# A change to a kernel

A Trainium2 kernel in Tile. Each change is traced through the code before it is run; then its result is given, and at the end why.

## The inputs

From the reference program:

~~~python
D_MODEL = 1024
BATCH = 1
SEQ = 1024
DEPTH = 1
PLE_DIM = 256
MLA_HEADS = 8
QK_NOPE = 64
QK_ROPE = 32
V_HEAD = 64
Q_LORA = 384
KV_LORA = 256
ROPE_THETA = 10000.0
Q_BLOCK = 128
SSM_WIDTH = 512
SSM_GROUP = 16
SSM_GROUPS = SSM_WIDTH // SSM_GROUP
SSM_STATE = 64
DT_MIN = 1e-3
DT_MAX = 1e-1
D_FF = 2816
LN_EPS = 1e-5
RMS_EPS = 1e-6
ALPHA = (2.0 * DEPTH) ** 0.25
BETA = (8.0 * DEPTH) ** -0.25
MLA_WIDTH = MLA_HEADS * V_HEAD
SPLIT_POINTS = (Q_LORA,
                Q_LORA + KV_LORA,
                Q_LORA + KV_LORA + QK_ROPE,
                Q_LORA + KV_LORA + QK_ROPE + SSM_WIDTH,
                Q_LORA + KV_LORA + QK_ROPE + SSM_WIDTH + D_MODEL)
IN_COLS = Q_LORA + KV_LORA + QK_ROPE + SSM_WIDTH + 2 * D_MODEL
kernel_name = "hybrid_mla_s5_macaron_deepnorm_encoder"
_first_inputs = setup_inputs
_narrow_inputs = setup_inputs
~~~

The reference program's inputs, by name, type and shape:

~~~text
x: float32 [1, 1024, 1024]
p: float32 [1, 1, 1024, 256]
ffn1_w1: float32 [1, 1024, 2816]
ffn1_w3: float32 [1, 1024, 2816]
ffn1_w2: float32 [1, 2816, 1024]
ln1_g: float32 [1, 1024]
ln1_b: float32 [1, 1024]
w_in: float32 [1, 1024, 3232]
q_norm_g: float32 [1, 384]
kv_norm_g: float32 [1, 256]
w_uq: float32 [1, 384, 8, 96]
w_uk: float32 [1, 256, 8, 64]
w_uv: float32 [1, 256, 8, 64]
w_o_attn: float32 [1, 512, 1024]
ssm_lam_re_f: float32 [1, 32, 64]
ssm_lam_im_f: float32 [1, 32, 64]
ssm_log_dt_f: float32 [1, 32]
ssm_b_re_f: float32 [1, 32, 64, 16]
ssm_b_im_f: float32 [1, 32, 64, 16]
ssm_c_re_f: float32 [1, 32, 16, 64]
ssm_c_im_f: float32 [1, 32, 16, 64]
ssm_lam_re_b: float32 [1, 32, 64]
ssm_lam_im_b: float32 [1, 32, 64]
ssm_log_dt_b: float32 [1, 32]
ssm_b_re_b: float32 [1, 32, 64, 16]
ssm_b_im_b: float32 [1, 32, 64, 16]
ssm_c_re_b: float32 [1, 32, 16, 64]
ssm_c_im_b: float32 [1, 32, 16, 64]
ssm_d: float32 [1, 32, 16]
w_glu: float32 [1, 512, 512]
w_o_ssm: float32 [1, 512, 1024]
w_out: float32 [1, 1024, 1024]
ln2_g: float32 [1, 1024]
ln2_b: float32 [1, 1024]
ffn2_w1: float32 [1, 1024, 2816]
ffn2_w3: float32 [1, 1024, 2816]
ffn2_w2: float32 [1, 2816, 1024]
ln3_g: float32 [1, 1024]
ln3_b: float32 [1, 1024]
ple_w_proj: float32 [1, 256, 1024]
ple_w_gate: float32 [1, 1024, 1024]
ln4_g: float32 [1, 1024]
ln4_b: float32 [1, 1024]
~~~

## The kernel

This version passes the check below. Parts that the changes do not touch are left out, as marked.

~~~python
from contextlib import ExitStack
from itertools import chain
import concourse.bass as bass
from concourse import mybir
from concourse.masks import make_identity
from concourse._compat import with_exitstack
F32 = mybir.dt.float32
F32R = mybir.dt.float32r
BF16 = mybir.dt.bfloat16
I32 = mybir.dt.int32
AF = mybir.ActivationFunctionType
ALU = mybir.AluOpType
AX = mybir.AxisListType
PSUM = bass.MemoryType.PSUM
DRAM = bass.MemoryType.DRAM
ALPHA = 2.0 ** 0.25
LN_EPS = 1e-5
RMS_EPS = 1e-6
D = 1024
NF = 22
HEADS = 8
SCALE = 96.0 ** -0.5
CH = 3
HB = 3
RAW = 4
NP = NF // 2
DUOS = [(p, min(2, NP - p)) for p in range(0, NP, 2)]
@with_exitstack
def layer_kernel(ctx, tc, A):
    nc = tc.nc
    enter = ctx.enter_context
    V, S, G, PE = nc.vector, nc.scalar, nc.gpsimd, nc.tensor
    cst = enter(tc.tile_pool(name="cst", bufs=1))
    wts = enter(tc.tile_pool(name="wts", bufs=3))
    xts = enter(tc.tile_pool(name="xts", bufs=4))
    sml = enter(tc.tile_pool(name="sml", bufs=4))
    dram = enter(tc.tile_pool(name="dram", bufs=1, space=DRAM))
    pup = enter(tc.tile_pool(name="pup", bufs=2, space=PSUM))
    pdn = enter(tc.tile_pool(name="pdn", bufs=4, space=PSUM))
    idt = cst.tile([128, 128], F32, name="idt")
    make_identity(nc, idt)
    def split(src, hi, lo):
        a = S.activation(hi, src, AF.Copy)
        return a, V.tensor_tensor(out=lo, in0=src, in1=hi.bitcast(F32), op=ALU.subtract)
    def load_raw(src, n=1024, note=None):
        raw = wts.tile([128, n], F32, tag="raw", bufs=RAW, name="raw")
        dma = nc.sync.dma_start(raw, src)
        if note is not None:
            note.append(dma)
        return raw
    def wload(src, tag="u", pool=None, bufs=None, n=1024):
        pool = pool or wts
        raw = load_raw(src, n)
        hi = pool.tile([128, n], F32R, tag=tag if tag == "v" else tag + "h", bufs=bufs, name="whi")
        lo = pool.tile([128, n], F32R, tag=tag if tag == "v" else tag + "l", bufs=bufs, name="wlo")
        split(raw, hi, lo)
        return hi, lo
    def mm3(out, pairs):
        n, last = 0, 3 * len(pairs) - 1
        for (ah, al), (bh, bl) in pairs:
            for a, b in ((ah, bh), (ah, bl), (al, bh)):
                PE.matmul(out, lhsT=a, rhs=b, start=(n == 0), stop=(n == last))
                n += 1
    def xtiles():
        hi = [xts.tile([128, 8, 512], F32R, tag="x", name="xhi") for _ in range(2)]
        lo = [xts.tile([128, 8, 512], F32R, tag="x", name="xlo") for _ in range(2)]
        return hi, lo
    def up(ps, w, xT, h):
        wh, wl = w
        mm3(ps, [((wh[:, k * 128:k * 128 + 128], wl[:, k * 128:k * 128 + 128]),
                  (xT[0][h][:, k, :], xT[1][h][:, k, :])) for k in range(8)])
    def up_pair(ps, ws, xT, h):
        for k in range(8):
            ks = slice(k * 128, k * 128 + 128)
            for p, (wh, wl) in zip(ps, ws):
                for i, (a, b) in enumerate(((wh, xT[0]), (wh, xT[1]), (wl, xT[0]))):
                    PE.matmul(p, lhsT=a[:, ks], rhs=b[h][:, k, :],
                              start=(k == 0 and i == 0), stop=(k == 7 and i == 2))
    def ln_params(t, g, b):
        for i, src in enumerate((g, b)):
            nc.sync.dma_start(t[:, i, :], src.to_broadcast([128, D]))
        return t[:, 0, :], t[:, 1, :]
    def layer_norm(a, sums, gt, bt, pool, out=None):
        nm, sq, v, y, rs = [sml.tile([128, 1], F32, tag=f"ln{i}", name=f"ln{i}") for i in range(5)]
        V.tensor_scalar(out=nm, in0=sums[:, 0:1], scalar1=sums[:, 1:2], scalar2=-1.0 / D,
                        op0=ALU.add, op1=ALU.mult)
        scratch = pool.tile([128, 1024], BF16, tag="s", bufs=2, name="scr")
        S.activation(scratch, a, AF.Square, bias=nm, accum_out=sq)
        V.tensor_scalar(out=v, in0=sq, scalar1=1.0 / D, scalar2=LN_EPS, op0=ALU.mult, op1=ALU.add)
        S.activation(sq, v, AF.Sqrt)
        V.reciprocal(y, sq)
        V.tensor_tensor(out=sq, in0=y, in1=y, op=ALU.mult)
        V.tensor_tensor(out=sq, in0=sq, in1=v, op=ALU.mult)
        V.tensor_scalar(out=sq, in0=sq, scalar1=-0.5, scalar2=1.5, op0=ALU.mult, op1=ALU.add)
        V.tensor_tensor(out=rs, in0=y, in1=sq, op=ALU.mult)
        cs = [slice(0, 1024)] if out is None else [slice(c, c + 512) for c in (0, 512)]
        for c in cs:
            V.scalar_tensor_tensor(out=a[:, c], in0=a[:, c], scalar=nm, in1=gt[:, c], op0=ALU.add, op1=ALU.mult)
        for c in cs:
            V.scalar_tensor_tensor(out=a[:, c], in0=a[:, c], scalar=rs, in1=bt[:, c], op0=ALU.mult, op1=ALU.add)
            if out is not None:
                nc.sync.dma_start(out[:, c], a[:, c])
    def transpose_in(a, j, xT, late):
        hi, lo = xT
        h, c = divmod(j, 4)
        cs = slice(c * 128, c * 128 + 128)
        n = 4 if late else 8
        for k0 in range(0, 8, n):
            t = (pdn if late else pup).tile([128, n * 128], F32, tag="dn" if late else "up", name="tln")
            for k in range(n):
                PE.transpose(t[:, k * 128:k * 128 + 128], a[:, (k0 + k) * 128:(k0 + k) * 128 + 128], idt)
            split(t.rearrange("p (k n) -> p k n", k=n), hi[h][:, k0:k0 + n, cs], lo[h][:, k0:k0 + n, cs])
    def blocks_of(xa, tb, tc_, td):
        a, b = slice(0, 4), slice(4, 8)
        return {1: [t[:, a, :] for t in xa], 2: [t[:, b, :] for t in xa],
                6: [t[:, a, :] for t in tb], 5: [t[:, b, :] for t in tb],
                7: [t[:, a, :] for t in tc_], 3: [t[:, b, :] for t in tc_],
                4: [td[:, a, :], td[:, b, :]]}
    def turned(srcs):
        t = pup.tile([128, 512 * len(srcs)], F32, tag="up", name="tln")
        for i, src in enumerate(srcs):
            for k in range(4):
                PE.transpose(t[:, i * 512 + k * 128:i * 512 + k * 128 + 128], src[:, k * 128:k * 128 + 128], idt)
        return t.rearrange("p (k n) -> p k n", n=128)
    def transpose_blocks(a, j, X):
        (xa, _, tc_, td), c = X, j % 4
        cs = slice(c * 128, c * 128 + 128)
        t = turned((a[j][:, 0:512], a[j][:, 512:1024]))
        if j < 4:
            split(t, xa[0][:, :, cs], xa[1][:, :, cs])
            return
        split(t[:, 0:4, :], td[:, 0:4, cs], td[:, 4:8, cs])
        split(t[:, 4:8, :], tc_[0][:, 4:8, cs], tc_[1][:, 4:8, cs])
    def differences(b11, b21, b12, b22):
        V.tensor_tensor(out=b22, in0=b22, in1=b12, op=ALU.subtract)
        V.tensor_tensor(out=b12, in0=b12, in1=b11, op=ALU.subtract)
        V.tensor_tensor(out=b11, in0=b22, in1=b11, op=ALU.add)
        V.tensor_tensor(out=b21, in0=b21, in1=b11, op=ALU.subtract)
    behind_splits = []
    def norm_in(steps, acc, gt, bt, xT, pool, done=None, lag=3, blocks=False):
        ready = []
        def bring(late):
            j = ready.pop(0)
            if blocks:
                transpose_blocks(acc, j, xT)
            else:
                transpose_in(acc[j], j, xT, late)
            if done:
                done(j)
        def finish(n=8):
            while ready and n:
                bring(True)
                n -= 1
        for j, sums in steps:
            with ExitStack() as after:
                for i in behind_splits:
                    after.enter_context(tc.issue_after(i.ins))
                layer_norm(acc[j], sums, gt, bt, pool)
            ready.append(j)
            if len(ready) > lag and ready[0] < 4:
                bring(False)
        return finish
    def down(acc, hs, ws, first, last):
        for j in range(8):
            sums = sml.tile([128, 2], F32, tag="sums", bufs=8, name="sums")
            for n in range(2):
                js, ns = slice(j * 128, j * 128 + 128), slice(n * 512, n * 512 + 512)
                p = pdn.tile([128, 512], F32, tag="dn", name="pd")
                mm3(p, [((h[0][:, js], h[1][:, js]), (w[0][:, ns], w[1][:, ns]))
                        for h, w in zip(hs, ws)])
                a = acc[j][:, ns]
                if first or last:
                    V.scalar_tensor_tensor(out=a, in0=a, scalar=ALPHA if first else 1.0, in1=p,
                                           op0=ALU.mult, op1=ALU.add,
                                           accum_out=sums[:, n:n + 1] if last else None)
                else:
                    V.tensor_tensor(out=a, in0=a, in1=p, op=ALU.add)
            yield j, sums
    def prod(out, a, b, first):
        n = 0
        for k in range(4):
            ks = slice(k * 128, k * 128 + 128)
            for x, y in ((a[0], b[0]), (a[0], b[1]), (a[1], b[0])):
                PE.matmul(out, lhsT=x[:, ks], rhs=y[:, k, :], start=(first and n == 0), stop=(n == 11),
                          skip_group_check=True)
                n += 1
    def slabs_in(src, p):
        return load_raw(src[p]), load_raw(src[p + NP])
    def sums_of(fp, r1, r2, hl=None):
        l, r = slice(0, 512), slice(512, 1024)
        if hl is None:
            hl = [wts.tile([128, 1024], F32R, tag=t, name=n) for t, n in (("uh", "whi"), ("ul", "wlo"))]
            split(r1, *hl)
        c = fp.tile([128, 1024], F32, tag="v", bufs=4, name="c")
        V.tensor_tensor(out=c[:, r], in0=r2[:, l], in1=r2[:, r], op=ALU.add)
        V.tensor_tensor(out=c[:, l], in0=c[:, r], in1=r1[:, l], op=ALU.subtract)
        sh, sl = [wts.tile([128, 1024], F32R, tag=t, name=n) for t, n in (("uh", "shi"), ("ul", "slo"))]
        split(c, sh, sl)
        V.tensor_tensor(out=r2[:, l], in0=r1[:, l], in1=r2[:, l], op=ALU.subtract)
        th, tl = [fp.tile([128, 1024], F32R, tag="v", bufs=4, name=n) for n in ("thi", "tlo")]
        split(r2, th, tl)
        V.tensor_tensor(out=r1[:, l], in0=r1[:, r], in1=c[:, l], op=ALU.subtract)
        f = fp.tile([128, 1024], F32R, tag="v", bufs=4, name="fhl")
# ... lines 204 to 207 left out
    def plain(B, ws, half, row, s):
        u, g = [pdn.tile([128, 512], F32, tag="dn", name=n) for n in ("pu", "pg")]
        for i, b in enumerate(((B[1], B[2]), (B[4], B[3]))[half]):
            for k in range(4):
                ks = slice(i * 512 + k * 128, i * 512 + k * 128 + 128)
                for o, w in zip((u, g), ws):
                    wh, wl = w[row]
                    for m, (x, y) in enumerate(((wh, 0), (wh, 1), (wl, 0))):
                        PE.matmul(o, lhsT=x[:, ks], rhs=b[y][:, k, :], start=(i == 0 and k == 0 and m == 0),
                                  stop=(i == 1 and k == 3 and m == 2), skip_group_check=True)
            yield
        S.activation(s, u, AF.Silu)
        V.scalar_tensor_tensor(out=s, in0=s, scalar=0.5, in1=g, op0=ALU.mult, op1=ALU.mult)
    def ffn_up(fp, X, w1, w3, hd, first):
        l, r = slice(0, 512), slice(512, 1024)
        def big(name):
            return fp.tile([128, 1024], F32, tag="a", bufs=8, name=name)
        def product(A, B, left, right, d21, begun):
            x, z = begun
            y = pup.tile([128, 512], F32, tag="up", name="py")
            S.activation(left[:, l], x, AF.Copy)
            prod(x, A[6], B[6], False)
            V.tensor_tensor(out=left[:, l], in0=left[:, l], in1=z, op=ALU.add)
            S.activation(left[:, r], x, AF.Copy)
            prod(y, A[5], B[5], True)
            S.activation(right[:, r], y, AF.Copy)
            prod(x, A[7], B[7], False)
            V.tensor_tensor(out=right[:, r], in0=right[:, r], in1=x, op=ALU.add)
            prod(y, A[3], B[3], False)
            V.tensor_tensor(out=left[:, r], in0=left[:, r], in1=y, op=ALU.add)
            prod(x, A[4], B[4], False)
            d21(x)
        def banks():
            return [pdn.tile([128, 512], F32, tag="dn", name=n) for n in ("px", "pz")]
        def start(A, B):
            x, z = banks()
            prod(x, A[1], B[1], True)
            prod(z, A[2], B[2], True)
            return x, z
        def finish(p, s1, s2):
            c1, c2 = big("c1"), big("c2")
            V.tensor_tensor(out=c1[:, l], in0=s1[:, r], in1=s2[:, r], op=ALU.add)
            V.tensor_tensor(out=c1[:, r], in0=c1[:, l], in1=s1[:, l], op=ALU.subtract)
            V.tensor_tensor(out=c2[:, l], in0=s1[:, l], in1=s1[:, r], op=ALU.subtract)
            V.tensor_tensor(out=c2[:, r], in0=s2[:, l], in1=c1[:, r], op=ALU.subtract)
            for i, t in ((1, s1[:, l]), (2, s2[:, l]), (4, s2[:, r]), (5, c1[:, l]), (6, c1[:, r]),
                         (7, c2[:, l]), (3, c2[:, r])):
                nc.sync.dma_start(hd[i - 1][p // 2][:, p % 2, :], t)
        s0, ends = first()
        for p in range(1, NP):
            A1 = sums_of(fp, *slabs_in(w1, p))
            begun = start(A1, X)
            if p == 1:
                ends()
                finish(0, *s0)
            s1, s2 = big("s1"), big("s2")
            product(A1, X, s1, s2, lambda x: S.activation(s2[:, l], x, AF.Silu), begun)
# ... lines 265 to 268 left out
            def times(x):
                V.scalar_tensor_tensor(out=s2[:, l], in0=s2[:, l], scalar=0.5, in1=x, op0=ALU.mult, op1=ALU.mult)
            product(A3, X, e1, e2, times, start(A3, X))
            V.scalar_tensor_tensor(out=s1, in0=s1, scalar=0.5, in1=e1, op0=ALU.mult, op1=ALU.mult)
            V.scalar_tensor_tensor(out=s2[:, r], in0=s2[:, r], scalar=0.5, in1=e2[:, r],
                                   op0=ALU.mult, op1=ALU.mult)
            finish(p, s1, s2)
    def ffn_down(fp, acc, x0, hd, w2, homes, hs):
        W, ends = {}, {}
        sums = [sml.tile([128, 2], F32, tag="sums", bufs=8, name="sums") for _ in range(8)]
        def block(i, q):
            p, n = DUOS[q]
            t, o = (W[i], p) if p < 8 else (ends[i[0]], 3 * i[1] + p - 8)
            return t[:, o:o + n, :]
        def fetch(i):
            if i[0] not in ends:
                ends[i[0]] = homes["end", i[0]]("w2e", F32)
            W[i] = homes[i]("w2w", F32)
            for q in range(len(DUOS)):
                p, n = DUOS[q]
                behind(lambda: nc.sync.dma_start(block(i, q), w2[i[0], i[1]][:, p:p + n, :]))
        def behind(load):
            if hs:
                with tc.issue_after(hs[-1].ins):
                    load()
            else:
                load()
        X = [pdn.tile([128, 512], F32, tag="dn", name="pd") for _ in range(4)]
        follows = {1: 5, 5: 6, 6: 3, 3: 7, 7: 2, 2: 4}
        ahead = None
        def hload(i, q):
            n = DUOS[q][1] * 512
            return load_raw(hd[i - 1][q].rearrange("p a b -> p (a b)")[:, 0:n], n, hs)
        def add(out, j, n, ps, first, last):
            a = acc[j][:, n * 512:n * 512 + 512]
            if first or last:
                V.scalar_tensor_tensor(out=a, in0=a, scalar=ALPHA if first else 1.0, in1=ps, op0=ALU.mult, op1=ALU.add,
                                       accum_out=sums[j][:, n:n + 1] if last else None)
            else:
                V.tensor_tensor(out=a, in0=a, in1=ps, op=ALU.add)
        b11, b12, b21, b22 = (0, 0), (0, 1), (1, 0), (1, 1)
        stages = ((1, 0, True, [(0, 0, True, False)]), (5, 1, True, [(4, 1, True, False)]),
                  (6, 0, False, [(0, 1, True, False)]), (3, 1, False, [(0, 1, False, True)]),
                  (7, 0, False, [(4, 1, False, True)]), (2, 1, True, [(0, 0, False, True)]),
                  (4, 0, False, [(4, 0, True, True)]))
        want = {1: b11, 5: b12, 6: b22, 2: b21}
        right = {1: b11, 5: b11, 6: b11, 3: b22, 7: b12, 2: b21, 4: b11}
        less = {5: (b12, b11), 6: (b22, b11), 7: (b22, b12), 4: (b21, b11)}
        for i, bank, fresh, reads in stages:
            if i == 1:
                fetch(want[i])
            if bank == 1 and fresh:
                yy = [pup.tile([128, 1024], F32, tag="up", name="pdy") for _ in range(2)]
                Y = [t[:, c:c + 512] for t in yy for c in (0, 512)]
            P = Y if bank else X
            held = []
            for q, (p, n) in enumerate(DUOS):
                if q == 0:
                    h = ahead or hload(i, 0)
                else:
                    h = hload(i, q)
                if q == len(DUOS) - 1 and i != 4:
                    ahead = hload(follows[i], 0)
                if q == 2 and i != 4 and follows[i] in want:
                    fetch(want[follows[i]])
                if q == 4 and i in (1, 5):
                    for j in range(4):
                        behind(lambda: nc.sync.dma_start(acc[j + (i == 5) * 4], x0[j + (i == 5) * 4]))
                w = block(right[i], q)
                if i in less:
                    x, y = (block(b, q) for b in less[i])
                    V.tensor_tensor(out=w, in0=x, in1=y, op=ALU.subtract)
                hh, hl = [wts.tile([128, 1024], F32R, tag=t, name=o) for t, o in (("uh", "hh"), ("ul", "hl"))]
                wh, wl = [fp.tile([128, 1024], F32R, tag="v", bufs=4, name=o) for o in ("wh", "wl")]
                split(h[:, 0:n * 512], hh[:, 0:n * 512], hl[:, 0:n * 512])
                last = split(w, *[t[:, 0:n * 512].rearrange("p (a b) -> p a b", a=n) for t in (wh, wl)])
                held.append((p, n, hh, hl, wh, wl))
                if i == 4 and 0 < q < 5:
                    behind_splits[:] = last
                    yield q - 1, sums[q - 1]
                    behind_splits.clear()
                if i == 4 and q == 4:
                    continue
                def part(t, first_p=held[0][0]):
                    for p, n, hh, hl, wh, wl in held:
                        for a in range(n):
                            ts = slice(a * 512 + t * 128, a * 512 + t * 128 + 128)
                            ws = slice(a * 512, a * 512 + 512)
                            for m, (x, y) in enumerate(((hh, wh), (hh, wl), (hl, wh))):
                                PE.matmul(P[t], lhsT=x[:, ts], rhs=y[:, ws], start=(fresh and p + a == 0 and m == 0),
                                          stop=(p + a == NP - 1 and m == 2), skip_group_check=True)
                for t in range(4):
                    part(t)
                    if q == len(DUOS) - 1:
                        for j, nn, first, last in reads:
                            add(None, j + t, nn, P[t], first, last)
                        if i == 4:
                            yield 4 + t, sums[4 + t]
                held = []
    def tok(t):
        return t.rearrange("(p j) d -> j p d", j=8)
    gad = dram.tile([8, 128, 1024], F32, name="gad")
    gbd = dram.tile([8, 128, 1024], F32, name="gbd")
    mbd = dram.tile([8, 128, 1024], F32, name="mbd")
    latd = dram.tile([6, 128, 1024], F32, name="latd")
    rmsd = dram.tile([2, 1, 1024], F32, name="rmsd")
    ud = dram.tile([4, 128, 1024], F32, name="ud")
    zd = dram.tile([4, 128, 1024], F32, name="zd")
    def half(state, h):
        for w, p in zip(*state):
            up(p[:, h * 512:h * 512 + 512], w, x1T, h)
    def begin(jobs):
        state = ([wload(A[src][m]) for src, m, _, _ in jobs],
                 [pup.tile([128, 1024], F32, tag="up", name="pg") for _ in jobs])
        half(state, 0)
        return state
    def project(ev, jobs, state=None):
        state = state or begin(jobs)
        half(state, 1)
        for (_, m, func, dst), p in zip(jobs, state[1]):
            o = ev.tile([128, 1024], F32, tag="ev", bufs=2, name="og")
            S.activation(o, p, func)
            nc.sync.dma_start(dst[m], o)
        return o
    gates = ([("w_gb", m, AF.Sigmoid, gbd) for m in range(8)]
             + [("w_ga", m, AF.Sigmoid, gad) for m in range(8)])
    x1d = dram.tile([8, 128, 1024], F32, name="x1d")
    def xx(name, dt=F32R, shape=(128, 8, 512)):
        return xts.tile(list(shape), dt, tag="x", name=name)
    hd = dram.tile([7, 6, 128, 2, 512], F32, name="hd")
    with tc.tile_pool(name="f1", bufs=1, reuse_waits="tile") as fp:
        def fx(name, dt=F32R, shape=(128, 8, 512)):
            return fp.tile(list(shape), dt, tag="x", bufs=3, name=name)
# ... lines 402 to 404 left out
        def first1():
            ws = []
            for name in ("ffn1_w1", "ffn1_w3"):
                raw = load_raw_tile()
                hl = [wts.tile([128, 1024], F32R, tag=t, name=n) for t, n in (("uh", "whi"), ("ul", "wlo"))]
                ws.append((raw, hl, A[name][0]))
            def part(c):
                for raw, (hi, lo), src in ws:
                    nc.sync.dma_start(raw[:, c], src[:, c])
                    split(raw[:, c], hi[:, c], lo[:, c])
            raws = [[None] * 4, [None] * 4]
            def bring(h, kp):
                raw = raws[h][kp] = fp.tile([128, 2, 512], F32, tag="a", bufs=8, name="rawx")
                for i in range(2):
                    nc.sync.dma_start(raw[:, i], A["xT"][h, :, 2 * kp + i, :])
                return raw
            part(slice(0, 256))
            for kp in range(4):
                raw = bring(0, kp)
                for i in range(2):
                    k = 2 * kp + i
# ... lines 426 to 430 left out
            for kp in range(4):
                bring(1, kp)
            more.append([fp.tile([128, 1024], F32R, tag="v", bufs=4, name=n) for n in ("whi", "wlo")])
            split(r2, *more[1])
# ... lines 435 to 450 left out
            for row, s in ((1, s2), (0, s1)):
                last.append(plain(X1, w, 1, row, s[:, r]))
                next(last[-1]), next(last[-1])
            for _ in last[0]:
# ... lines 455 to 457 left out
            def ends():
                for _ in last[1]:
                    pass
                for kp in range(2):
                    split(raws[0][kp + 2], td[:, 2 * kp:2 * kp + 2], td[:, 2 * kp + 4:2 * kp + 6])
            return (s1, s2), ends
        def load_raw_tile():
            return wts.tile([128, 1024], F32, tag="raw", bufs=RAW, name="raw")
        ffn_up(fp, X1, A["ffn1_w1"], A["ffn1_w3"], hd, first1)
        acc = [fp.tile([128, 1024], F32, tag="a", bufs=8, name="acc") for _ in range(8)]
        homes = {(0, 0): fx, ("end", 0): fx, (0, 1): xx, (1, 1): xx, ("end", 1): xx, (1, 0): xx}
        hs = []
        dn = ffn_down(fp, acc, tok(A["x"]), hd, A["ffn1_w2"], homes, hs)
        def spill(j):
            nc.sync.dma_start(x1d[j], acc[j])
        first = next(dn)
        with tc.issue_after(hs[-8].ins):
            ln = ln_params(fx("ln", F32, (128, 2, 1024)), A["ln1_g"], A["ln1_b"])
        x1T = xtiles()
        finish = norm_in(chain([first], dn), acc, *ln, x1T, fp, spill, 2)
        us = [wload(A["w_u"][m]) if m < 3 else wload(A["w_u"][m], "v", fp, 4) for m in range(4)]
        for h in range(2):
            if h == 0:
                ps = [t[:, c:c + 512] for t in [pup.tile([128, 1024], F32, tag="up", name="pu") for _ in range(2)]
                      for c in (0, 512)]
            else:
                ps = [pdn.tile([128, 512], F32, tag="dn", name="pu") for _ in range(4)]
            for c in (0, 256) if h == 0 else (None,):
                for w, p in zip(us, ps):
                    if c is None:
                        up(p, w, x1T, h)
                    else:
                        mm3(p[:, c:c + 256], [(tuple(t[:, k * 128:k * 128 + 128] for t in w),
                                               tuple(t[0][:, k, c:c + 256] for t in x1T)) for k in range(8)])
            if h == 0:
                finish()
            for m, p in enumerate(ps):
                o = fp.tile([128, 512], F32, tag="s", bufs=2, name="ou")
                S.activation(o, p, AF.Copy)
                nc.sync.dma_start(ud[m][:, h * 512:h * 512 + 512], o)
    def latents(ev, tp):
        ones = tp.tile([128, 1], F32, name="ones")
        V.memset(ones, 1.0)
        def t(i, shape=(128, 512)):
            return tp.tile(list(shape), F32, tag=("WTr", "WTi", "M")[i], bufs=2, name="r")
        def squares(i, m0, n):
            tot = [t(0), t(0)]
            for m in range(m0, m0 + n):
                o = project(ev, [("w_lat", m, AF.Copy, latd)])
                for h in range(2):
                    sq = tot[h] if m == m0 else t(1)
                    S.activation(sq, o[:, h * 512:h * 512 + 512], AF.Square)
                    if m > m0:
                        last = V.tensor_tensor(out=tot[h], in0=tot[h], in1=sq, op=ALU.add)
            return tot, last
        def roots(i, n, tot):
            p = pdn.tile([128, 512], F32, tag="dn", name="pms")
            for j in range(8):
                PE.matmul(p[:, j:j + 1], lhsT=tot[j // 4][:, j % 4 * 128:j % 4 * 128 + 128], rhs=ones,
                          start=True, stop=True)
            v, s, y = [sml.tile([128, 8], F32, tag=f"rms{k}", bufs=2, name="rms") for k in range(3)]
            V.tensor_scalar(out=v, in0=p[:, 0:8], scalar1=1.0 / (128 * n), scalar2=RMS_EPS,
                            op0=ALU.mult, op1=ALU.add)
            S.activation(s, v, AF.Sqrt)
            V.reciprocal(y, s)
            V.tensor_tensor(out=s, in0=y, in1=y, op=ALU.mult)
            V.tensor_tensor(out=s, in0=s, in1=v, op=ALU.mult)
            V.tensor_scalar(out=s, in0=s, scalar1=-0.5, scalar2=1.5, op0=ALU.mult, op1=ALU.add)
            V.tensor_tensor(out=y, in0=y, in1=s, op=ALU.mult)
            nc.sync.dma_start(rmsd[i].rearrange("a (j p) -> p (a j)", j=8), y)
        q, _ = squares(0, 0, 3)
        kv, last = squares(1, 3, 2)
        roots(0, 3, q)
        project(ev, [("w_lat", 5, AF.Copy, latd)])
        roots(1, 2, kv)
        return last
    def attention(ap, ssm_out, second):
        Ps, qs, vts, pts, wq = {}, {}, {}, {}, []
        ap.tile([128, 1024], F32, tag="P", bufs=3, name="P0")
        tab = ap.tile([128, 1024], F32, name="tab")
        kt = [[ap.tile([128, 1024], F32R, name=f"k{e}{i}") for i in range(2)] for e in range(2)]
        nc.sync.dma_start(tab, A["rope"])
        odd = dict(nope=slice(64, 128), plain=slice(32, 64), swap=slice(0, 32), both=slice(0, 64), rows=slice(0, 128))
        even = dict(nope=slice(0, 64), plain=slice(64, 96), swap=slice(96, 128), both=slice(64, 128), rows=slice(0, 96))
        kr = load_raw(latd[5])
        G.tensor_tensor(out=kr, in0=kr, in1=tab, op=ALU.mult)
        for e, R in enumerate((even, odd)):
            r = R["plain"]
# ... lines 546 to 549 left out
        def values(hd):
            w = wload(A["w_uv"][hd // 4], n=512)
            vt = bp.tile([128, 8, 512], F32R, tag="vt", bufs=1, name="vt")
            for j in range(8):
                p = pdn.tile([128, 512], F32, tag="dn", name="pv")
                js = slice(j * 128, j * 128 + 128)
                mm3(p[:, 0:256], [((ckv[k][0][:, js], ckv[k][1][:, js]),
                                   tuple(t[:, k * 256:k * 256 + 256] for t in w)) for k in range(2)])
                v4 = vt[:, j, :].rearrange("p (a b c) -> p a b c", a=2, b=4)
                split(p[:, 0:256].rearrange("p (a b c) -> p a b c", a=2, b=2),
                      v4[:, :, 0:4:3, :], v4[:, :, 1:3, :])
            vts[hd // 4] = vt
        def keys(pr):
            w = wload(A["w_uk"][pr], n=256)
            for h in range(2):
                sl = slice(h * 512, h * 512 + 512)
                p = pdn.tile([128, 512], F32, tag="dn", name="pk")
                mm3(p, [(tuple(t[:, k * 128:k * 128 + 128] for t in w),
                         (ckv[k][0][:, sl], ckv[k][1][:, sl])) for k in range(2)])
                for R, d in ((even, kt[0]), (odd, kt[1])):
                    r = R["nope"]
                    split(p[r], d[0][r, sl], d[1][r, sl])
        def queries(hd, h):
            e = hd % 2
            R = (even, odd)[e]
            if h == 0:
                wq[:] = wload(A["w_uq"][hd], n=384)
                qs[hd] = [ap.tile([128, 1024], F32R, tag=t, bufs=2, name=t) for t in ("qh", "ql")]
# ... lines 578 to 582 left out
            p = pdn.tile([128, 512], F32, tag="dn", name="pq")
            mm3(p, [(tuple(t[:, k * 128:k * 128 + 128] for t in wq),
                     (cq[k][0][:, sl], cq[k][1][:, sl])) for k in range(3)])
            t = ap.tile([128, 512], F32, tag="qt", bufs=2, name="qt")
            n, b, r = R["nope"], R["both"], R["plain"]
            S.activation(t[b], p[b], AF.Copy)
            split(p[n], qh[n], ql[n])
            G.tensor_tensor(out=t[b], in0=t[b], in1=tab[b, sl], op=ALU.mult)
            V.tensor_tensor(out=t[r], in0=t[r], in1=t[R["swap"]], op=ALU.add)
            S.activation(qh[r], t[r], AF.Copy)
            G.tensor_tensor(out=ql[r], in0=t[r], in1=qh[r].bitcast(F32), op=ALU.subtract)
        def weights(i):
# ... lines 595 to 599 left out
            p = pup.tile([128, 1024], F32, tag="up", name="ps")
# ... lines 601 to 603 left out
            mx = sml.tile([128, 1], F32, tag="mx", name="mx")
            sm = sml.tile([128, 1], F32, tag="sm", name="sm")
            V.reduce_max(mx, p, axis=AX.X)
            V.tensor_scalar(out=mx, in0=mx, scalar1=-SCALE, scalar2=None, op0=ALU.mult)
            P = ap.tile([128, 1024], F32, tag="P", bufs=3, name="P")
# ... lines 609 to 612 left out
        def turn(i):
            P = Ps.pop(i)
            if i % 2 == 0:
                where = [("pt0", "pt1"), ("ps0", "ps1")][i % 4 // 2], ("pt0", "pt1")
                pts[i // 2] = [[bp.tile([128, 4, 256], F32R, tag=tag, name="pt", bufs=2 if tag[1] == "t" else 1)
                                for tag in tags] for tags in where]
            cs = slice((i % 2) * 128, (i % 2) * 128 + 128)
            for q in range(2):
                tp = pdn.tile([128, 512], F32, tag="dn", name="tpp")
                for k in range(4):
                    PE.transpose(tp[:, k * 128:k * 128 + 128],
                                 P[:, (q * 4 + k) * 128:(q * 4 + k) * 128 + 128], idt)
                h, l = pts[i // 2][q]
                split(tp.rearrange("p (k n) -> p k n", k=4), h[:, :, cs], l[:, :, cs])
        def mix(i):
            hd, n = divmod(i, 4)
            pr, e = divmod(hd, 2)
            vt, pt = vts[hd // 4], pts.pop(i)
            p = pdn.tile([128, 512], F32, tag="dn", name="pov")
            c0 = (pr % 2) * 256 + e * 128
            for k in range(8):
                for b in range(2):
                    PE.matmul(p[:, 0:256], lhsT=vt[:, k, c0:c0 + 128], rhs=pt[k // 4][b][:, k % 4, :],
                              start=(k == 0 and b == 0), stop=(k == 7 and b == 1))
            o = ap.tile([128, 256], F32, tag="o", bufs=2, name="o")
            r, x = (slice(0, 64), slice(64, 128)) if e == 0 else (slice(64, 128), slice(0, 64))
            S.activation(o[r], p[x, 0:256], AF.Copy)
            V.tensor_tensor(out=o[r], in0=o[r], in1=p[r, 0:256], op=ALU.add)
            cs = slice(n * 256, n * 256 + 256)
            S.activation(Oh[r, pr, cs], o[r], AF.Copy)
            G.tensor_tensor(out=Ol[r, pr, cs], in0=o[r], in1=Oh[r, pr, cs].bitcast(F32), op=ALU.subtract)
        def ahead(i):
            hd, n = divmod(i, 8)
            if i < 64:
                if i and i % 16 == 0:
                    keys(hd // 2)
                weights(i)
                for h in range(2):
                    b = i + 7 - 3 * h
                    if b % 8 == 0 and 0 < b < 64:
                        queries(b // 8, h)
        keys(0)
# ... lines 655 to 664 left out
        Oh, Ol = [xts.tile([128, 4, 1024], F32R, tag="x", name="mx") for _ in range(2)]
# ... lines 666 to 674 left out
                values(4)
            ahead(2 * u + 5)
        return Oh, Ol
    def slab4(w, i):
        return [tuple(t[:, (i * 4 + k) * 128:(i * 4 + k) * 128 + 128] for t in w) for k in range(4)]
    aside, left = ExitStack(), ExitStack()
    pool = lambda stack, name, **kw: stack.enter_context(
        tc.tile_pool(name=name, bufs=1, reuse_waits="tile", **kw))
    sp = pool(left, "s5")
    s5p = pool(left, "s5p")
    step = s5_branch(tc, A, ud, zd, sp, s5p, dram, pdn, idt)
    next(step)
    step.send(latents(sp, s5p))
    for t in range(8):
        if t:
            next(step)
        for _ in range(1 if t in (0, 7) else 2):
            project(sp, [gates.pop(0)])
    job = [gates.pop(0)]
    begun = begin(job)
    last = next(step)
    with tc.issue_after(last.ins):
        project(sp, job, begun)
        project(sp, gates)
    zh, zl = [xts.tile([128, 4, 1024], F32R, tag="x", name="zs") for _ in range(2)]
    for m in range(4):
        for h in range(2):
            cs = slice(h * 512, h * 512 + 512)
            t = s5p.tile([128, 512], F32, tag=("c_re", "c_im", "bb_re", "bb_im", "T1r", "T1i", "Wr", "Wi")[2 * m + h],
                         name="zi")
            nc.sync.dma_start(t, zd[m][:, cs])
            split(t, zh[:, m, cs], zl[:, m, cs])
    left.close()
    ckp, shs = pool(aside, "ckp", side="right"), ExitStack()
    shp = pool(shs, "shp", side="right")
    sh, sl_ = [shp.tile([128, 4, 1024], F32R, name=n) for n in ("sh", "sl")]
    with tc.tile_pool(name="s5z", bufs=1, reuse_waits="tile") as zp:
        gq = zp.tile([128, 5], F32, name="gq")
# ... lines 713 to 715 left out
        for m in range(4):
            z = zp.tile([128, 1024], F32, tag="zT", bufs=4, name="zT")
            nc.sync.dma_start(z, zd[m])
            zT.append(z)
        lat, rstd = {}, {}
        for i, ms in ((1, (3, 4)), (0, (0, 1, 2))):
            r = zp.tile([128, 1024], F32, tag="rms", bufs=2, name="rms")
            nc.sync.dma_start(r, rmsd[i].to_broadcast([128, 1024]))
            for m in ms:
                lat[m] = zp.tile([128, 1024], F32, tag="lat", bufs=5, name="lat")
                nc.sync.dma_start(lat[m], latd[m])
                rstd[m] = r
        for m in range(4):
            w = wg[m // 2]
            p = pup.tile([128, 1024], F32, tag="up", name="pglu")
            for h in range(2):
                cs = slice(h * 512, h * 512 + 512)
                mm3(p[:, cs], [(wk, (zh[:, k, cs], zl[:, k, cs])) for k, wk in enumerate(slab4(w, m % 2))])
                s = zp.tile([128, 512], F32, tag="sg", bufs=2, name="sg")
# ... lines 735 to 737 left out
        ca, cb = [xts.tile([128, 4, 1024], F32R, tag="x", name="mx") for _ in range(2)]
        ckl = ckp.tile([128, 2, 1024], F32R, name="ckl")
        cq = [(ca[:, k, :], cb[:, k, :]) for k in range(3)]
        ckv = [(ca[:, 3, :], ckl[:, 0, :]), (cb[:, 3, :], ckl[:, 1, :])]
        for i in (3, 4, 0, 1, 2):
# ... lines 743 to 745 left out
            split(lat[i], hi, lo)
    gt = []
    def ssm_out(ms):
        for mm in ms:
            w = wload(A["w_o_ssm"][mm])
            for m in (2 * mm, 2 * mm + 1):
                if m % 4 == 0:
                    gt[:] = [xts.tile([128, 4, 1024], F32, tag="x", name="gb")]
                    for i in range(4):
                        nc.sync.dma_start(gt[0][:, i, :], gbd[m + i])
                o = gt[0][:, m % 4, :]
                p = pup.tile([128, 1024], F32, tag="up", name="pyb")
                for h in range(2):
# ... lines 759 to 761 left out
                nc.sync.dma_start(mbd[m], o)
    mp = pool(left, "mla")
    def second():
        shs.close()
        return pool(aside, "mlb", side="right")
    Oh, Ol = attention(mp, ssm_out, second)
    left.close()
    aside.close()
    x2d = dram.tile([8, 128, 1024], F32, name="x2d")
    fa = enter(tc.tile_pool(name="fa", bufs=1, reuse_waits="tile"))
    with tc.tile_pool(name="f2", bufs=1, reuse_waits="tile") as fp:
        acc = [fa.tile([128, 1024], F32, tag="a", bufs=8, name="acc") for _ in range(8)]
        for j in range(8):
            nc.sync.dma_start(acc[j], x1d[j])
        gt, bt = ln_params(fp.tile([128, 2, 1024], F32, name="ln"), A["ln2_g"], A["ln2_b"])
        mg = []
        def merge(m, w, hs, ws):
            ws.append(wload(A["w_out"][m], "d", fp, CH))
            if m % 4 == 0:
                mg[:] = [xts.tile([128, 4, 1024], F32, tag="x", name="mg") for _ in range(2)]
# ... lines 782 to 785 left out
            hh = fp.tile([128, 1024], F32R, tag="hh", bufs=HB, name="mh")
            hl = fp.tile([128, 1024], F32R, tag="hl", bufs=HB, name="ml")
            hs.append((hh, hl))
            p = pup.tile([128, 1024], F32, tag="up", name="pya")
            for h in range(2):
                sl = slice(h * 512, h * 512 + 512)
                mm3(p[:, sl], [(wk, (Oh[:, k, sl], Ol[:, k, sl])) for k, wk in enumerate(slab4(w, m % 2))])
                t = fp.tile([128, 512], F32, tag="s", bufs=2, name="mt")
# ... lines 794 to 796 left out
        def mix():
            todo = None
            for c0, c1 in ((0, 2), (2, 5), (5, 8)):
# ... lines 800 to 804 left out
                if todo:
                    for step in down(acc, *todo, c0 == 2, False):
                        pass
                todo = hs, ws
            yield from down(acc, *todo, False, True)
        steps = mix()
        first = next(steps)
        xa, tb = [[xx(n + e) for e in "hl"] for n in ("xa", "tb")]
        X2 = [xa, tb, None, None]
        def store(j):
            nc.sync.dma_start(x2d[j], acc[j])
        finish = norm_in(chain([first], steps), acc, gt, bt, X2, fp, store, 3, True)
    fb = enter(tc.tile_pool(name="fb", bufs=1, reuse_waits="tile"))
    class Both:
        def tile(self, *args, **kw):
            return (fa if kw.get("tag") == "a" else fb).tile(*args, **kw)
    def x16(name, dt=F32R, shape=(128, 8, 512)):
        return fb.tile(list(shape), dt, tag="x", bufs=3, name=name)
    fp = Both()
    X2[2:] = [[x16("tch"), x16("tcl")], x16("td")]
    X2b = blocks_of(*X2)
    def first2():
        l, r = slice(0, 512), slice(512, 1024)
        w = [[None, None], [None, None]]
        for row, i, name in ((0, 0, "ffn2_w1"), (0, 1, "ffn2_w3"), (1, 0, "ffn2_w1"), (1, 1, "ffn2_w3")):
            if row and i:
                hl = [fp.tile([128, 1024], F32R, tag="v", bufs=4, name=n) for n in ("whi", "wlo")]
# ... lines 832 to 835 left out
        s1, s2 = [wts.tile([128, 1024], F32, tag="raw", bufs=RAW, name="raw") for _ in range(2)]
        for _ in plain(X2b, w, 0, 0, s1[:, l]):
            pass
        finish(2)
        for _ in plain(X2b, w, 0, 1, s2[:, l]):
            finish(2)
        cs = [slice(c * 128, c * 128 + 128) for c in range(4)]
        c, last = 0, []
        for row, s in ((1, s2), (0, s1)):
            last.append(plain(X2b, w, 1, row, s[:, r]))
            for _ in range(2):
                next(last[-1])
                differences(acc[c][:, l], acc[c][:, r], acc[c + 4][:, l], acc[c + 4][:, r])
                t = turned((acc[c][:, l], acc[c + 4][:, l]))
                split(t, tb[0][:, :, cs[c]], tb[1][:, :, cs[c]])
                c += 1
# ... lines 852 to 855 left out
        for c in (0, 2):
            t = turned((acc[c + 4][:, r], acc[c + 5][:, r]))
            for i in range(2):
                split(t[:, 4 * i:4 * i + 4], tch[:, 0:4, cs[c + i]], tcl[:, 0:4, cs[c + i]])
        def ends():
            for _ in last[1]:
                pass
            td = X2[3]
            for c in (0, 2):
                t = turned((acc[c][:, r], acc[c + 1][:, r]))
                for i in range(2):
                    split(t[:, 4 * i:4 * i + 4], td[:, 0:4, cs[c + i]], td[:, 4:8, cs[c + i]])
        return (s1, s2), ends
    ffn_up(fp, X2b, A["ffn2_w1"], A["ffn2_w3"], hd, first2)
    acc = [fa.tile([128, 1024], F32, tag="a", bufs=8, name="acc") for _ in range(8)]
    hs = []
    dn = ffn_down(fp, acc, x2d, hd, A["ffn2_w2"], {(0, 0): xx, ("end", 0): xx, (0, 1): xx, (1, 1): xx,
                                               ("end", 1): x16, (1, 0): x16}, hs)
    first = next(dn)
    with tc.issue_after(hs[-8].ins):
        gt, bt = ln_params(x16("ln", F32, (128, 2, 1024)), A["ln3_g"], A["ln3_b"])
    x3T = [[f(n) for _ in range(2)] for f, n in ((xx, "xhi"), (x16, "xlo"))]
    finish = norm_in(chain([first], dn), acc, gt, bt, x3T, fp, lag=2)
    gt, bt = ln_params(x16("ln", F32, (128, 2, 1024)), A["ln4_g"], A["ln4_b"])
    pq = xx("pq", F32R, (128, 4, 1024))
    pT = []
    for k in range(2):
        split(load_raw(A["pT"][k]), pq[:, 2 * k, :], pq[:, 2 * k + 1, :])
        pT.append((pq[:, 2 * k, :], pq[:, 2 * k + 1, :]))
    sums4 = []
    wq = xx("wq", F32R, (128, 4, 1024))
    for n in range(2):
        ns = slice(n * 512, n * 512 + 512)
        def extra(i, src):
            if n == 0:
                hl = [fp.tile([128, 1024], F32R, tag="v", bufs=4, name=m) for m in ("whi", "wlo")]
            else:
                hl = [wq[:, 2 * i + e, :] for e in range(2)]
            split(load_raw(src), *hl)
            return hl
        wg = [extra(0, A["ple_w_gate"][n, i]) if i > 2 else wload(A["ple_w_gate"][n, i]) for i in range(4)]
        wp = extra(1, A["ple_w_proj"][n])
        for j in range(8):
            if n == 0 and j == 4:
                finish()
            h, c = divmod(j, 4)
            cs, js = slice(c * 128, c * 128 + 128), slice(j * 128, j * 128 + 128)
            p = pdn.tile([128, 512], F32, tag="dn", name="pgate")
# ... lines 904 to 906 left out
            q = pdn.tile([128, 512], F32, tag="dn", name="pproj")
            mm3(q, [((pT[k][0][:, js], pT[k][1][:, js]),
                     tuple(w[:, k * 512:k * 512 + 512] for w in wp)) for k in range(2)])
            s = fp.tile([128, 512], F32, tag="s", bufs=2, name="gs")
            S.activation(s, p, AF.Sigmoid)
            V.tensor_tensor(out=s, in0=s, in1=q, op=ALU.mult)
            if n == 0:
                sums4.append(sml.tile([128, 2], F32, tag="sums", bufs=8, name="sums4"))
            V.scalar_tensor_tensor(out=acc[j][:, ns], in0=acc[j][:, ns], scalar=ALPHA, in1=s,
                                   op0=ALU.mult, op1=ALU.add, accum_out=sums4[j][:, n:n + 1])
            if n == 1:
# ... lines 918 to 923 left out
MAGIC = 12582912.0
def s5_branch(tc, A, ud, zd, keep, pool, dram, pdn, idt):
    nc = tc.nc
    V, S, G, PE = nc.vector, nc.scalar, nc.gpsimd, nc.tensor
    MUL, ADD, SUB = ALU.mult, ALU.add, ALU.subtract
    def tile(shape, tag, bufs=1, dt=F32):
        return pool.tile([128] + shape, dt, tag=tag, bufs=bufs, name=tag)
    def load(name, shape):
        t = tile(shape, name)
        nc.sync.dma_start(t, A[name])
        return t
    slots, room = {}, []
    def t32(name):
        if name not in slots:
            if not room:
                t = tile([16, 32], ("t2", "t3", "Xr")[len(slots) // 16])
                room.extend(t[:, i, :] for i in range(16))
            slots[name] = room.pop()
        return slots[name]
    def tt(out, a, b, op, eng=G):
        eng.tensor_tensor(out=out, in0=a, in1=b, op=op)
    def ts(out, a, s1, op0, s2=None, op1=None, eng=G):
        if op1 is None:
            eng.tensor_scalar(out=out, in0=a, scalar1=s1, scalar2=None, op0=op0)
        else:
            eng.tensor_scalar(out=out, in0=a, scalar1=s1, scalar2=s2, op0=op0, op1=op1)
    def stt(out, a, s, b, op0, op1, eng=G):
        if eng is V:
            V.scalar_tensor_tensor(out=out, in0=a, scalar=s, in1=b, op0=op0, op1=op1)
            return
        w = pool.tile([128, 32], F32, tag="w", bufs=2, name="w")
        G.tensor_scalar(out=w, in0=a, scalar1=s, scalar2=None, op0=op0)
        G.tensor_tensor(out=out, in0=w, in1=b, op=op1)
    def horner(out, x, coef, eng=G):
        ts(out, x, coef[-1], MUL, eng=eng)
        for c in coef[-2::-1]:
            stt(out, out, c, x, ADD, MUL, eng)
    def exp(out, x):
        q, r, p, z = t32("eq"), t32("er"), t32("ep"), t32("ez")
        ei = pool.tile([128, 32], I32, tag="ei", bufs=1, name="ei")
# ... lines 964 to 975 left out
    def floor_half(out, x):
        ts(out, x, 0.5, MUL, -0.25, ADD)
        ts(out, out, MAGIC, ADD)
        ts(out, out, MAGIC, SUB)
# ... lines 980 to 1006 left out
    def cmul(outr, outi, a, b, tmp, eng=G):
        tt(outr, a[0], b[0], MUL, eng)
        tt(tmp, a[1], b[1], MUL, eng)
        tt(outr, outr, tmp, SUB, eng)
        tt(outi, a[0], b[1], MUL, eng)
        tt(tmp, a[1], b[0], MUL, eng)
        tt(outi, outi, tmp, ADD, eng)
    cr, ci = load("c_re", [32, 16]), load("c_im", [32, 16])
    br, bi = tile([32, 16], "bb_re"), tile([32, 16], "bb_im")
    PV = [tile([32, 8], f"PV{i}") for i in range(2)]
    PW = [tile([32, 8], f"PW{i}") for i in range(2)]
# ... lines 1018 to 1048 left out
    def bc(t, n):
        return t[:, :, None].to_broadcast([128, 32, n])
    bigs = {V: tile([32, 16], "v1"), G: tile([32, 16], "v2")}
    def tmp(n, eng=G):
        return bigs[eng][:, :, 0:n]
# ... lines 1054 to 1074 left out
    def normed(a, b):
        tt(x3, a, a, MUL)
        tt(x4, b, b, MUL)
        tt(x3, x3, x4, ADD)
        ts(x3, x3, -0.5, MUL, 1.5, ADD)
        tt(a, a, x3, MUL)
        tt(b, b, x3, MUL)
# ... lines 1082 to 1101 left out
    kd = dram.tile([8, 64, 240], F32, name="kd")
    def gen(t):
        ss = slice(4 * t, 4 * t + 4)
        B4 = [128, 4, 8, 16]
        def x(a):
            return a[:, ss, :, None].to_broadcast(B4)
        def y(a):
            return a[:, ss, None, :].to_broadcast(B4)
# ... lines 1110 to 1119 left out
        WT = []
        for w, tag in ((Wr, "WTr"), (Wi, "WTi")):
            ps = pdn.tile([128, 512], F32, tag="dn", name="pw")
# ... lines 1123 to 1132 left out
        pk = pdn.tile([128, 512], F32, tag="dn", name="pkx")
# ... lines 1134 to 1137 left out
        K = tile([240], "K")
# ... lines 1139 to 1145 left out
        M = tile([4, 128], "M", 2)
# ... lines 1147 to 1149 left out
        C_, S_ = tile([4, 8, 16], "Cw"), tile([4, 8, 16], "Sw")
        with tc.issue_after(tie.ins) if t == 0 else ExitStack():
            cmul(C_, S_, (x(T2[0]), x(T2[1])), (y(T1[0]), y(T1[1])), g2, V)
        CS = [o.rearrange("p s a b -> p s (a b)") for o in (C_, S_)]
        return Vf, WT, M, CS
    def scan(t, ops):
        Vf, WT, M, (C_, S_) = ops
        E = []
        for i in range(2):
            e = pdn.tile([128, 512], F32, tag="dn", name="pe")
# ... lines 1160 to 1176 left out
        X = x1, x3 = tile([4, 128], "Xr"), tile([4, 128], "Xi")
# ... lines 1178 to 1190 left out
    def read_out(t, ops, X):
        Vf, _, M, _ = ops
        yp = pdn.tile([128, 512], F32, tag="dn", name="py")
# ... lines 1194 to 1204 left out
    U = keep.tile([128, 32, 128], F32, name="U")
# ... lines 1206 to 1212 left out
    for t in range(8):
        X = scan(t, ops)
        nxt = gen(t + 1) if t < 7 else None
        yield
        last = read_out(t, ops, X)
        ops = nxt
    yield last
def pack(inputs):
# ... lines 1221 to 1223 left out
    def slab(w):
        k, m = w.shape
        return w.reshape(k // 128, 128, m // 128, 128).transpose(2, 1, 0, 3).reshape(m // 128, 128, k)
    def slab2(w):
        t = slab(w)
        m, _, k = t.shape
        return t.reshape(m // 2, 2, 128, k).transpose(0, 2, 1, 3).reshape(m // 2, 128, 2 * k)
    def rows2(w):
        k, n = w.shape
        return w.reshape(k // 256, 2, 128, n).transpose(0, 2, 1, 3).reshape(k // 256, 128, 2 * n)
# ... lines 1234 to 1267 left out
    def lanes(name):
        return np.stack([a[f"ssm_{name}_f"][0], a[f"ssm_{name}_b"][0]])
# ... lines 1270 to 1278 left out
    out["eye16"] = np.tile(np.eye(16, dtype=np.float32), (8, 1))
# ... lines 1280 to 1287 left out
def kernel(**inputs):
# ... lines 1289 to 1293 left out
    for name, a in pack(inputs).items():
        arrays[f"in_{name}_dram"] = a
        aps[name] = nc.dram_tensor(f"in_{name}_dram", a.shape, mybir.dt.from_np(a.dtype),
                                   kind="ExternalInput").ap()
    aps["out"] = nc.dram_tensor("out_0_dram", (1024, 1024), F32, kind="ExternalOutput").ap()
# ... lines 1299 to 1303 left out
~~~

## The check

Each version is built for the chip and then run in the instruction-level simulator with its race detector on. The run must end, and the outputs must be finite and agree with the reference within bounds. A version can fail by a data race, a semaphore race, a deadlock, NaN or inf, wrong values, a read of memory that it has not written, or a refusal by the build. The simulator fills memory that was never written with NaN and refuses most reads of bytes that still belong to an earlier tile. Tile gives a tile its slot at its first write; tiles of one tag take their slots in the order in which the code first writes them, while other ready work may be reordered; a deadlock over slots is found when the kernel is built.

## Change 1, to the kernel above

~~~diff
--- before.py
+++ after.py
@@ -137,8 +137,8 @@
         V.tensor_tensor(out=b11, in0=b22, in1=b11, op=ALU.add)
         V.tensor_tensor(out=b21, in0=b21, in1=b11, op=ALU.subtract)
     behind_splits = []
-    def norm_in(steps, acc, gt, bt, xT, pool, done=None, lag=3, blocks=False):
-        ready = []
+    def norm_in(steps, acc, gt, bt, xT, pool, done=None, lag=3, blocks=False, hold=False):
+        ready, left = [], []
         def bring(late):
             j = ready.pop(0)
             if blocks:
@@ -147,11 +147,18 @@
                 transpose_in(acc[j], j, xT, late)
             if done:
                 done(j)
-        def finish(n=8):
+        def finish(n=8, late=True):
+            while left and late:
+                j, sums = left.pop(0)
+                layer_norm(acc[j], sums, gt, bt, pool)
+                ready.append(j)
             while ready and n:
-                bring(True)
+                bring(late)
                 n -= 1
         for j, sums in steps:
+            if hold and j > 3:
+                left.append((j, sums))
+                continue
             with ExitStack() as after:
                 for i in behind_splits:
                     after.enter_context(tc.issue_after(i.ins))
@@ -474,7 +481,7 @@
         with tc.issue_after(hs[-8].ins):
             ln = ln_params(fx("ln", F32, (128, 2, 1024)), A["ln1_g"], A["ln1_b"])
         x1T = xtiles()
-        finish = norm_in(chain([first], dn), acc, *ln, x1T, fp, spill, 2)
+        finish = norm_in(chain([first], dn), acc, *ln, x1T, fp, spill, 2, hold=True)
         us = [wload(A["w_u"][m]) if m < 3 else wload(A["w_u"][m], "v", fp, 4) for m in range(4)]
         for h in range(2):
             if h == 0:
@@ -483,6 +490,8 @@
             else:
                 ps = [pdn.tile([128, 512], F32, tag="dn", name="pu") for _ in range(4)]
             for c in (0, 256) if h == 0 else (None,):
+                if c == 256:
+                    finish(late=False)
                 for w, p in zip(us, ps):
                     if c is None:
                         up(p, w, x1T, h)
@@ -524,13 +533,19 @@
             V.tensor_tensor(out=s, in0=s, in1=v, op=ALU.mult)
             V.tensor_scalar(out=s, in0=s, scalar1=-0.5, scalar2=1.5, op0=ALU.mult, op1=ALU.add)
             V.tensor_tensor(out=y, in0=y, in1=s, op=ALU.mult)
-            nc.sync.dma_start(rmsd[i].rearrange("a (j p) -> p (a j)", j=8), y)
+            def store():
+                q = pdn.tile([128, 512], F32, tag="dn", name="prs")
+                PE.transpose(q[0:8, 0:128], y, idt)
+                o = sp.tile([8, 128], F32, tag="ev", bufs=2, name="or")
+                S.activation(o, q[0:8, 0:128], AF.Copy)
+                nc.sync.dma_start(rmsd[i].rearrange("a (j p) -> (a j) p", j=8), o)
+            return store
         q, _ = squares(0, 0, 3)
         kv, last = squares(1, 3, 2)
-        roots(0, 3, q)
+        stores = [roots(0, 3, q)]
         project(ev, [("w_lat", 5, AF.Copy, latd)])
-        roots(1, 2, kv)
-        return last
+        stores.append(roots(1, 2, kv))
+        return last, stores
     def attention(ap, ssm_out, second):
         Ps, qs, vts, pts, wq = {}, {}, {}, {}, []
         ap.tile([128, 1024], F32, tag="P", bufs=3, name="P0")
@@ -684,12 +699,15 @@
     s5p = pool(left, "s5p")
     step = s5_branch(tc, A, ud, zd, sp, s5p, dram, pdn, idt)
     next(step)
-    step.send(latents(sp, s5p))
+    last, stores = latents(sp, s5p)
+    step.send(last)
     for t in range(8):
         if t:
             next(step)
         for _ in range(1 if t in (0, 7) else 2):
             project(sp, [gates.pop(0)])
+        while stores:
+            stores.pop(0)()
     job = [gates.pop(0)]
     begun = begin(job)
     last = next(step)
~~~

### Trace

1. The diff in order.
   - `norm_in` gains `hold` and a list `left`. With `hold`, steps with `j > 3` go to `left` instead of `layer_norm`.
   - `finish(n=8, late=True)` first normalises `left` if `late`, then calls `bring(late)`.
   - The ffn1 call passes `hold=True` with lag 2.
   - In the w_u loop, `finish(late=False)` runs at `c == 256`. It touches PSUM tag "up" or "dn" through `transpose_in`, and `x1T`.
   - `roots` returns `store`, which transposes `y` through a pdn "dn" bank, copies to an `sp` tile of tag "ev" and stores to `rmsd[i]`.
   - `latents` returns `last, stores`. The caller sends `last` and runs the stores after the first gate projection.

2. Who normalises what, run by hand. `ffn_down` yields `q - 1` for q = 1..4, so j = 0..3, then `4 + t`, so j = 4..7. With lag 2:
   - j = 0 and j = 1 only append.
   - j = 2 gives three entries, `ready[0]` = 0, so `bring(False)` turns j = 0.
   - j = 3 turns j = 1, leaving `ready` = [2, 3].
   - j = 4..7 go to `left` and `continue`.

   Before the change, j = 4 and j = 5 of this loop turned 2 and 3, and both were turned before any w_u matmul was written. Now 2 and 3 are still waiting when `norm_in` returns.

3. Does the first w_u pass read unwritten columns of `x1T`? At h = 0, c = 0 the operands are `t[0][:, k, 0:256]`. `transpose_in` writes `cs = c * 128 .. + 128` with c = j % 4, so columns 0:256 come from j = 0 and 1, both turned by then. That read is covered. At c = 256 the columns 256:512 come from j = 2 and 3, and `finish(late=False)` is placed before those matmuls, so the program order of write and read is right.

4. Which PSUM does that `finish(late=False)` need? The `while left and late` loop is skipped. `bring(False)` calls `transpose_in(acc[j], j, xT, False)`. There `n = 4 if late else 8` gives 8, and the tile is `pup.tile([128, 1024], F32, tag="up")`. One trip over k0 makes one such tile, 4096 bytes, two banks. Two calls, for j = 2 and j = 3, need two tiles of tag "up", one after the other.

5. How many slots has "up", and who holds them at that moment? `pup = ... bufs=2`, so two slots of two banks; `pdn` has 4 of one bank, and 4 + 4 fills the 8 banks of PSUM that the Trainium skill gives on its PSUM page. At h = 0, `ps` is cut from `[pup.tile([128, 1024], F32, tag="up", name="pu") for _ in range(2)]` at columns 0 and 512. Tiles take slots at first write. In the c = 0 trip, `for w, p in zip(us, ps)` covers four entries: m = 0 and 1 write pu tile 0, m = 2 and 3 write pu tile 1, each by `mm3(p[:, 0:256], ...)`. So both "up" slots are taken by the two pu tiles before `finish(late=False)` is reached.

6. Can a pu tile be released before the tln tile must be written? The pu tiles are later accessed by the c = 256 trip, `mm3(p[:, 256:512], ...)`, and then by `S.activation(o, p, AF.Copy)` in the `for m, p in enumerate(ps)` loop. A release depends on all accessors, so the earliest release of either pu tile is after its last `S.activation`. Following the chain:
   - the tln tile for j = 2 waits for a release of an "up" slot;
   - a pu release waits for its `S.activation` copies, which wait for the c = 256 matmuls into it;
   - the c = 256 matmuls read `x1T` columns 256:512 of half 0;
   - columns 256:384 are written by `split(t...)` from the j = 2 tln tile, which has no slot.

   The chain closes on itself.

7. Could reordering escape the cycle? Tiles of one tag are first written in code order, so tln j = 2 cannot be written before pu 0 and pu 1. Moving the c = 256 matmuls earlier would break the tracked read after write on `x1T`. Nothing releases the pu tiles early, since pu 0 is read only once m = 0 and 1 have both halves. Could j = 2 have been turned through `pdn`? Only with `late` true, and the call passes false. The earlier "up" tiles (tln j = 0 and 1, the `yy` pair of `ffn_down`) are read out before and their slots are what the pu tiles took; they add no third slot. The cycle holds on every schedule.

8. The later `finish()` at h = 0: `left` holds (4..7, sums), `layer_norm` runs on `acc[4..7]`, then `bring(True)` through "dn". `sums` has bufs 8 for eight tiles, so the held sums stay live. The `scr` tiles of tag "s" come before the `ou` tiles in code order, both 2048 bytes a partition. In this place no slot cycle appears.

9. Other callers: the `f2` and ffn2 norms pass no `hold`, `left` is empty there, and `finish(2)` acts as before. The `left` in `norm_in` is local and does not disturb the later `left` ExitStack.

10. `store` in `roots`: `y` is [128, 8] fp32 in SBUF, so the transpose gives [8, 128] in PSUM, partitions 0:8, and the identity is fp32 128 x 128. TensorE writes PSUM and ScalarE reads it, both allowed by the access table of the Trainium skill's PSUM page, and the DMA reads the SBUF tile `o`. `rmsd[i]` is [1, 1024]; "(a j) p" places element (j, p) at j * 128 + p, the same address as the old "p (a j)" form. `y` has tag "rms2" with bufs 2 for two calls of `roots`, so both survive until stored. `sp` is the enclosing function's name, bound before `latents` runs, and `i` is the parameter of each `roots` call, so no late binding goes wrong. `rmsd` is read only after `left.close()`, in the s5z block.

11. `latents` sends `last` separately, the same value into `step.send`. The stores run inside t = 0 after one projection and use one "dn" bank each, read out at once. `scan` and `read_out` are partly left out, but the bank of `store` waits on nothing they produce after it.

12. Weighing. The rms rewrite and the deferred norms of rows 4..7 trace cleanly. The one fault is at `finish(late=False)`: a third live "up" tile is wanted while both slots are held by accumulators that need that tile's result. It does not depend on timing and is met while slots are assigned, before any simulated data exist. The forecast is a deadlock, found when the kernel is built.

Verdict before the run: it deadlocks (chance of passing: 3 in 100).

### Result

The version deadlocked.

~~~text
DeadlockException: Deadlock detected!
Tile raw_5596 (needed by I-5597, InstDMACopy from kernel.py::47) is waiting for a slot of tag 'raw' (without tag= or offset=, a tile's tag is its name) of pool 'wts' (bufs=4); all of that tag's slots are held by raw_5346, raw_5406, raw_5470, raw_5536.
Tile whi_5348 (needed by I-5350, InstActivation from kernel.py::43) is waiting for a slot of tag 'uh' of pool 'wts' (bufs=3); all of that tag's slots are held by whi_4553, whi_4559, whi_4565.
Tile tln_4673 (needed by I-4674, InstMatmult from kernel.py::111) is waiting for a slot of tag 'up' of pool 'pup' (bufs=2); all of that tag's slots are held by pu_4575, pu_4576.
If the tiles on a line above must be live at the same time, raise bufs= for their tag or give some of them another tag.
  line 1317, in kernel: with _tile.TileContext(nc, schedule_with_timeline_sim=True) as tc:
~~~

## Trying a fix

Steps 5 to 7 found it: tln_4673 is the j = 2 turn, pu_4575 and pu_4576 the holders of "up"; whi_4553, whi_4559, whi_4565 and the raw line follow. Turns 2 and 3 need banks outside "up": the "dn" path serves, without normalising `left` early.

~~~diff
--- before.py
+++ after.py
@@ -154,5 +154,5 @@
                 ready.append(j)
             while ready and n:
-                bring(late)
+                bring(True)
                 n -= 1
         for j, sums in steps:
~~~

Rows 2 and 3 now take two one-bank "dn" tiles each; the four `X` banks of `ffn_down` are freed by adds already written, and the h = 1 `pu` tiles come later. `late=False` still leaves rows 4..7 in `left`, so the split of the work stays. The remaining risk is a fault hidden behind the deadlock, chiefly the `store` transposes, which take "dn" and "ev" slots beside left-out lines of `scan` and `gen`. Chance of passing: 88 in 100.

The patched version passed the check.

The run confirms that no slot cycle is left and that the outputs hold in the simulator; the patched version was not run on a chip. The patch cures the fault for the check: the held norms and the turns between the two passes stay. It gives up the one-tile turn of rows 2 and 3, which becomes two "dn" tiles per row. No run tested the rms hunk alone.

## Why change 1 failed

Tile's rule decides: a slot is held until all accessors of its tile are done, and the tiles of one tag are first written in code order. Before the change, `norm_in` itself turned rows 2 and 3 before the `pu` tiles were first written, so their turns borrowed "up" slots and gave them back while no unfinished accumulator held one.

On a chip. The build stops while the instructions are being ordered, so no program exists and nothing reaches a chip.

The trace in hindsight. Steps 5 to 7 decided it, and their cycle holds. One clause of step 7 is too strict: the copy of m = 0 needs only the two passes of m = 0, and it is the release of pu 0 that waits for both m = 0 and m = 1.

Step 2 describes the old loop as turning 2 and 3 at j = 4 and j = 5, before any w_u matmul was written. That is right by `len(ready) > lag and ready[0] < 4`, so the count stands.

The result agrees with step 7 that reordering frees no slot. In step 11 it is the caller, not `latents`, that sends `last`, as step 1 says. Step 11 also rested partly on left-out lines of `scan` and `read_out`; the patched version keeps the rms stores and the held norms, so the check accepted them together.

To carry over. When the first write of a tile, in PSUM or SBUF, is moved to a place where earlier tiles of its tag are still in use, count the slots that those tiles hold. The build deadlocks if all slots of the tag are held and the release of each needs the moved tile's result, as with a turn placed between the c = 0 and c = 256 passes that write the two column halves of the same `pu` tiles.
